# A change to a kernel

A Trainium2 kernel in Tile. Each change is traced through the code before it is run; then its result is given, and at the end why.

## The inputs

From the reference program:

~~~python
D_MODEL = 1024
BATCH = 1
SEQ = 1024
DEPTH = 1
DEC_BATCH = 1
DEC_SEQ = 256
PAST_LEN = 128
D_CONV = D_MODEL
CONV_WIDTH = 3
D_MLSTM = D_MODEL
N_MLSTM_HEADS = 4
HEAD_DIM = D_MLSTM // N_MLSTM_HEADS
CHUNK = 128
N_GATE_SLOTS = 4
D_IN = 4 * D_CONV + 5 * D_MLSTM + N_GATE_SLOTS * N_MLSTM_HEADS + 2 * D_MODEL
EPS = 1e-6
NEG_BIG = -1e30
kernel_name = "hybrid_conv_mlstm_bidir_encoder"
_drawn_inputs = setup_inputs
def setup_inputs(seed: int = 0) -> dict:
    key = jax.random.key(seed)
    ks = jax.random.split(key, 20)
    f32 = jnp.float32
    D = D_MODEL
    nrm = lambda k, shape, s: jax.random.normal(k, shape, f32) * s
    forget_base = 3.0 + jnp.linspace(0.0, 3.0, N_MLSTM_HEADS, dtype=f32)
    b_gates = jnp.stack([
        nrm(ks[0], (DEPTH, N_MLSTM_HEADS), 0.1),
        forget_base + nrm(ks[1], (DEPTH, N_MLSTM_HEADS), 0.1),
        nrm(ks[2], (DEPTH, N_MLSTM_HEADS), 0.1),
        forget_base + nrm(ks[3], (DEPTH, N_MLSTM_HEADS), 0.1),
    ], axis=1)
    return {
        "x_prompt": nrm(ks[4], (BATCH, SEQ, D), 1.0),
        "x_sample": nrm(ks[5], (DEC_BATCH, DEC_SEQ, D), 1.0),
        "c_prompt": nrm(ks[6], (BATCH, D), 1.0),
        "c_sample": nrm(ks[7], (DEC_BATCH, D), 1.0),
        "w_ada": nrm(ks[8], (DEPTH, D, 3 * D), 0.1 * D ** -0.5),
        "b_ada": nrm(ks[9], (DEPTH, 3 * D), 0.02),
        "norm_g": 1.0 + nrm(ks[10], (DEPTH, D), 0.02),
        "w_in": nrm(ks[11], (DEPTH, D, D_IN), D ** -0.5),
        "b_gates": b_gates,
        "conv_w": nrm(ks[12], (DEPTH, CONV_WIDTH, D_CONV), CONV_WIDTH ** -0.5),
        "conv_b": nrm(ks[13], (DEPTH, D_CONV), 0.02),
        "mh_norm_g": 1.0 + nrm(ks[14], (DEPTH, D_MLSTM), 0.02),
        "w_proj_conv": nrm(ks[15], (DEPTH, D_CONV, D), D_CONV ** -0.5),
        "w_proj_mlstm": nrm(ks[16], (DEPTH, D_MLSTM, D), D_MLSTM ** -0.5),
        "w_out": nrm(ks[17], (DEPTH, D, D), D ** -0.5),
        "final_norm_g": 1.0 + nrm(ks[18], (D,), 0.02),
    }
def setup_inputs(seed=0):
    import zlib
    import numpy as np
    out = dict(_drawn_inputs(seed))
    spreads = {}
    factors = {'b_ada': 6.929,
     'norm_g': 8.0,
     'b_gates': 4.101,
     'conv_b': 172.109,
     'mh_norm_g': 200.0,
     'w_proj_mlstm': 3.117,
     'final_norm_g': 22.149}
    for name, (base, spread) in spreads.items():
        noise = np.random.default_rng([zlib.crc32(name.encode()), seed]).standard_normal(out[name].shape)
        drawn = base * np.exp(spread * noise) if base else spread * noise
        out[name] = jnp.asarray(drawn.astype(out[name].dtype))
    for name, factor in factors.items():
        out[name] = (out[name] * factor).astype(out[name].dtype)
    return out
~~~

## The kernel

This version passes the check below. Parts that the changes do not touch are left out, as marked.

~~~python
from contextlib import ExitStack
from itertools import chain
import concourse.bass as bass
import concourse.tile as tile
from concourse import mybir
from concourse.masks import make_identity
from concourse._compat import with_exitstack
F32 = mybir.dt.float32
F32R = mybir.dt.float32r
AF = mybir.ActivationFunctionType
ALU = mybir.AluOpType
DRAM = bass.MemoryType.DRAM
PSUM = bass.MemoryType.PSUM
P = 128
# ... lines 15 to 17 left out
T = T0 + T1
NH = 4
HD = 256
NC = T // P
EPS = 1e-6
KSC = HD ** -0.5
# ... lines 24 to 28 left out
SEQS = [(0, 8), (8, 2)]
# ... lines 30 to 50 left out
    def buf(self, pool, shape, dt, tag, bufs, t=None):
        b = self.Buf(pool, shape, dt, tag, bufs, t)
        self.places.setdefault((id(pool), tag), []).append(b)
        return b
    def op(self, eng, us, f, r=(), w=(), after=(), low=False, slack=0.0):
        o = self.Op()
        o.eng, o.us, o.f, o.low, o.step, o.n, o.played, o.slack = eng, us, f, low, self.step, len(self.ops), False, slack
        o.before = set(after)
        for t in r:
            if t in self.writer:
                o.before.add(self.writer[t])
        for t in w:
            o.before.update(self.readers.get(t, ()))
            if t in self.writer:
                o.before.add(self.writer[t])
        for t in w:
            self.writer[t], self.readers[t] = o, []
        for t in r:
            if t not in w:
                self.readers.setdefault(t, []).append(o)
        o.before.discard(o)
        o.bufs = list(dict.fromkeys(b for t in (*r, *w) for b in (t if isinstance(t, tuple) else (t,)) if isinstance(b, self.Buf)))
        for b in o.bufs:
            b.users.append(o)
        self.ops.append(o)
        return o
# ... lines 77 to 79 left out
        after, count = {}, {}
# ... lines 81 to 161 left out
):
    nc = tc.nc
    V, A, G, PE = nc.vector, nc.scalar, nc.gpsimd, nc.tensor
# ... lines 165 to 174 left out
    const = ctx.enter_context(tc.tile_pool(name="const", bufs=1))
# ... lines 176 to 206 left out
    A.dma_start(rows[0:8, :], c_prompt.rearrange("a (r p) -> (a r) p", p=P))
    A.dma_start(rows[8:16, :], c_sample.rearrange("a (r p) -> (a r) p", p=P))
    A.dma_start(rows[RSH:RSH + 16, :], b_ada[0, 0:2 * D].rearrange("(r p) -> r p", p=P))
    A.dma_start(rows[RNG:RNG + 8, :], norm_g.rearrange("a (r p) -> (a r) p", p=P))
    A.dma_start(rows[RMH:RMH + 8, :], mh_norm_g.rearrange("a (r p) -> (a r) p", p=P))
    A.dma_start(rows[RCW:RCW + 24, :], conv_w.rearrange("a w (r p) -> (a w r) p", p=P))
    A.dma_start(rows[RCB:RCB + 8, :], conv_b.rearrange("a (r p) -> (a r) p", p=P))
# ... lines 214 to 222 left out
    gcol = const.tile([P, 4, 2, NH, NC], F32, name="gcol")
# ... lines 224 to 227 left out
    A.dma_start(b32[0:16, :], b_gates.rearrange("a s h -> (a s h)").rearrange("(x o) -> x o", o=1))
# ... lines 229 to 239 left out
    def split_w(pool, src, eng, shape=(P, 4, P)):
        wh = pool.tile(list(shape), F32R, tag="wh", name="wh")
        wl = pool.tile(list(shape), F32R, tag="wl", name="wl")
        A.copy(wh[:], src)
# ... lines 244 to 248 left out
    op, buf = board.op, board.buf
    hand = ctx.enter_context(ExitStack())
    hand.enter_context(tc.manual_schedule(engines={e.engine for e in (V, A, G, PE, nc.sync)}))
# ... lines 252 to 270 left out
    def split_op(src, r, shape=(P, 4, P)):
        wh, wl = (buf(wp, list(shape), F32R, nm, 4) for nm in ("wh", "wl"))
        op("ACT", .63, lambda: A.copy(wh[:], src()), r=r, w=[wh])
# ... lines 274 to 307 left out
    def both_parts(nm, src, ks=range(4)):
        for i in ks:
# ... lines 310 to 312 left out
            op("ACT", .73, lambda hi=hi, x=x: A.copy(hi(), x[:]), r=[(x, 0), (x, 1)], w=[bh])
# ... lines 314 to 319 left out
    def beginning():
# ... lines 321 to 331 left out
        def norm_x(cs):
            n, s = len(cs), slice(cs[0], cs[-1] + 1)
            sq = [("ssq", c) for c in cs]
            for c in cs:
                on_dve = c % 2 and c < 8
                (out, jt), (x, tok) = junks[on_dve], x_at[c]
                if on_dve:
                    op("DVE", 1.3, lambda c=c, x=x, out=out: V.tensor_tensor_reduce(
                        out=out(), in0=x(), in1=x(), op0=ALU.mult,
                        op1=ALU.add, scale=1.0, scalar=0.0, accum_out=ssq[:, c:c + 1]), r=[tok], w=[jt, ("ssq", c)])
                else:
                    op("ACT", 1.35, lambda c=c, x=x, out=out: A.activation(
                        out(), x(), AF.Square, bias=zero[:, 0:1], scale=1.0,
# ... lines 345 to 347 left out
            r, t = (const.tile([P, n], F32, name=f"{nm}{cs[0]}") for nm in ("rr", "rt"))
            op("ACT", .3, lambda: A.activation(r[:], ssq[:, s], AF.Sqrt, bias=zero[:, 0:1], scale=1.0), r=sq, w=[("rr", cs[0])])
# ... lines 350 to 355 left out
            op("DVE", 1.0, newton, r=[*sq, ("rr", cs[0])], w=[("rst", cs[0])])
            for c in cs:
                x, tok = x_at[c]
                op("DVE", .75, lambda c=c, x=x: V.tensor_scalar(out=x(), in0=x(), scalar1=rst[:, c:c + 1], scalar2=None,
                                                                op0=ALU.mult), r=[tok, ("rst", cs[0])], w=[tok])
        def turn_x(cs, kts):
            t0, tn = cs[0] * P, len(cs) * P
            l, smp = t0 // TH2, int(cs[0] > 7)
            for kt in kts:
                px = misc_buf()
                dst, d0 = xt[kt // 4, l][kt % 4], t0 % TH2
                def turn(px=px, kt=kt):
                    for j, c in enumerate(cs):
                        PE.transpose(px[:, j * P:(j + 1) * P], x_at[c][0]()[:, kt * P:(kt + 1) * P], ident[:])
                op("PE", .14 * len(cs), turn, r=[x_at[c][1] for c in cs], w=[px])
                sc, sh, tok = s1[:, kt, smp:smp + 1], shf[:, kt, smp:smp + 1], ("s1", kt // 4)
                if kt % 2 == (cs[0] in (3, 8)):
                    op("ACT", .37 + .1 * len(cs), lambda px=px, dst=dst, d0=d0, sc=sc, sh=sh: A.activation(
                        dst[:, d0:d0 + tn], px[:, :tn], AF.Identity, bias=sh, scale=sc), r=[px, tok], w=[(dst, int(d0 > 0))])
                else:
                    op("DVE", .39 + .1 * len(cs), lambda px=px, dst=dst, d0=d0, sc=sc, sh=sh: V.tensor_scalar(
# ... lines 377 to 379 left out
        op("ACT", 1.3, lambda: A.activation(ssq[:, 0:1], zero[:], AF.Sqrt, bias=zero[:, 0:1], scale=1.0), w=[("ssq", 0)])
# ... lines 381 to 392 left out
        def adaln(i):
# ... lines 394 to 406 left out
            for j in range(2):
                m, f = buf(cp, [P, 4, P], F32, "comb", 5), (V.tensor_copy, A.copy)[j]
# ... lines 409 to 432 left out
        for kt in lows:
            board.step = kt - 10
            for cs in GROUPS[:2]:
                turn_x(cs, [kt])
# ... lines 437 to 440 left out
        for kt in lows:
            board.step = kt - 2
            for cs in GROUPS[2:]:
                turn_x(cs, [kt])
        board.step = 2
        combine(B12, B12, B11)
        for kt in lows:
            board.step = -4 + kt
            for cs in GROUPS[:2]:
                turn_x(cs, [kt + 4])
            both_parts("b21", B21, [kt])
        for k in range(2, 12):
# ... lines 453 to 455 left out
            if k == 2:
                board.step = -6
                for kt in highs:
                    board.step = -6 + kt // 2 - 2
                    for cs in GROUPS[2:]:
                        turn_x(cs, [kt])
# ... lines 462 to 485 left out
    def tanh_half(out, in_):
        A.activation(out, in_, AF.Tanh, bias=zero[:, 0:1], scale=0.5)
# ... lines 488 to 502 left out
    class Strassen:
# ... lines 504 to 567 left out
        def e_11(self, acc):
# ... lines 569 to 571 left out
            op("ACT", .69, lambda: A.copy(two(p1()), acc[:, :, 0:TQ]), r=[acc], w=[p1.tok])
# ... lines 573 to 610 left out
    def go(k):
# ... lines 612 to 617 left out
        def mm(k_):
            wh, wl = w
            mh, ml = (MOV[mv][part][k_]() for part in range(2))
            for n, (st_, m_) in enumerate(((wh, mh), (wh, ml), (wl, mh))):
                for q in range(2):
                    PE.matmul(acc[:, q, 0:TQ], st_[:, k_, :], m_[:, q * TQ:(q + 1) * TQ],
                              start=k_ == 0 and n == 0, stop=k_ == 3 and n == 2)
        for k_ in range(4):
            op("PE", .84, lambda k_=k_: mm(k_), r=[*w, *((MOV_B[mv][part][k_]) for part in range(2))] + ([acc] if k_ else []),
# ... lines 627 to 644 left out
        to = {}
# ... lines 646 to 663 left out
    def conv_pairs(j):
        to = {}
# ... lines 666 to 699 left out
        def mul_cv(sl, last=False):
            def f(t):
                cv = Slice(to["cv"], sl)
                mul(cv, t)
                if last:
                    H = new_q()
                    op("ACT", .73, lambda: A.copy(H().bitcast(F32R), cv()), r=[cv.tok], w=[H.tok])
# ... lines 707 to 715 left out
    def by_tokens(dst, t, r0, l):
        vt = new_q()
        op("DVE", .85, lambda: V.transpose(vt(), t()), r=[t.tok], w=[vt.tok])
        for a in range(4):
            cs = slice(r0 + 32 * a, r0 + 32 * a + 32)
            store(80, dst[l * TH2:(l + 1) * TH2, cs].rearrange("(b i) j -> i b j", i=32),
                  lambda a=a: vt()[32 * a:32 * a + 32].rearrange("p (b j) -> p b j", j=32), [vt.tok])
    def head_pair(col, dst, h):
        def result(b, l):
            r0 = h * HD + b * P
# ... lines 726 to 731 left out
        return Strassen(col + h * HD, col + h * HD + P, result(0, 0), result(1, 0), result(0, 1), result(1, 1))
    def head_pairs(hs):
        return [head_pair(col, dst, h) for h in hs for col, dst in ((CK, kT_dr), (CV, None), (CQ, qT_dr))]
    pre_f, pre_i = (gcol[:, k].rearrange("p d h c -> p d (h c)") for k in range(2))
    def gate_inputs():
# ... lines 737 to 747 left out
        def gate_product(*terms):
            acc = buf(psX, [P, 2, 512], F32, "acc", 3)
            for i, (k0, mv) in enumerate(terms):
                def mm(i=i, k0=k0, mv=mv):
                    for k in range(4):
                        for n in range(2):
                            m = MOV[mv][n][k]()
                            for q in range(2):
                                PE.matmul(acc[0:32, q, 0:TQ], gw()[:, k0 + k, :], m[:, q * TQ:(q + 1) * TQ],
                                          start=i + k + n == 0, stop=i == len(terms) - 1 and k == 3 and n == 1)
                op("PE", 2.35, mm, r=[w, *MOV_B[mv][0], *MOV_B[mv][1]] + ([acc] if i else []), w=[acc], slack=2.0)
# ... lines 759 to 763 left out
        op("ACT", .69, lambda: A.activation(two(gb()[0:32, :]), head(first), AF.Identity, bias=b32[:, 0:1], scale=1.0),
# ... lines 765 to 784 left out
    def recurrences():
# ... lines 786 to 825 left out
        then("ACT", .4)(lambda: A.activation(e[:], e[:], AF.Exp, bias=zero[:, 0:1], scale=1.0))
# ... lines 827 to 887 left out
        def _():
            for (c0, n) in SEQS:
                for dst, src in ((d0, bl), (d1, sm)):
                    V.tensor_copy(hc(dst, 0)[:, :, c0 + 1:c0 + n], hc(src, 0)[:, :, c0:c0 + n - 1])
                    V.tensor_copy(hc(dst, 1)[:, :, c0:c0 + n - 1], hc(src, 1)[:, :, c0 + 1:c0 + n])
# ... lines 893 to 903 left out
        def kind(k):
            return gcol[:, k].rearrange("p d h c -> p d (h c)")
# ... lines 906 to 917 left out
        def _():
            for t, sc in ((kind(1), 1.0), (kind(2), -1.0), (kind(3), 1.0), (dv, 1.0)):
                A.activation(t, t, AF.Exp, bias=zero[:, 0:1], scale=sc)
# ... lines 921 to 948 left out
    def weights(i):
        gx = gcol[:, 0].rearrange("p d h c -> p d (h c)")
# ... lines 951 to 955 left out
        for d in range(2):
            for j in range(2):
                op("ACT", .39, lambda d=d, j=j: A.activation(abc()[:, d, j, :], abc()[:, d, j, :], AF.Exp,
                                                             bias=gx[:, d, 2 * i + j:2 * i + j + 1], scale=1.0),
# ... lines 960 to 993 left out
        advance(ends[n + 1])
    advance(ends[9])
    def first_y():
        res = []
        for n in range(2):
            res.append([buf(hp, [P, 4, TH2], F32R, ("b00", "b10")[n] + part, 1) for part in "HL"])
            for t, src in zip(res[-1], yc_dr):
                t.open = True
                for k in (0, 2):
                    load(640, lambda t=t, k=k: fp(t[:, k:k + 2]),
                         src[:].rearrange("(k p) t -> p k t", p=P)[:, 4 * n + k:4 * n + k + 2, 0:TH2], (), [(t, k)])
        return res
    third = {}
    for k in range(at[0], len(todo)):
        n, m = divmod(k - at[0], 7)
        board.step = k
        if n < KT and m == 0:
            third[n] = thirds(n)
        if n < KT and m == 6:
            third[n]()
        go(k)
    board.step = len(todo) - 4
    y_c = first_y()
    raws_c = [raw_tile() for _ in range(2)]
    for j, raw in enumerate(raws_c):
        load(512, lambda raw=raw: raw[:], wpc[:, 4 * j:4 * j + 4, 0:2 * P], (), [raw])
    board.step = len(todo) - 2
    ws_c = [[split_op(lambda raw=raw, m=m: raw[:, :, m * P:(m + 1) * P], [raw]) for raw in raws_c] for m in range(2)]
    for ws in ws_c:
        for w in ws:
            for b in w:
                b.open = True
    board.KB_US, board.FIRST = 385.0, 5.0
    board.play()
    board.KB_US, board.FIRST = Board.KB_US, Board.FIRST
    rstack.close()
    sstack.close()
    xstack.close()
    hstack.close()
    pstack.close()
    bstack = ctx.enter_context(ExitStack())
    psB = bstack.enter_context(tc.tile_pool(name="psB", bufs=3, space=PSUM))
    psM = bstack.enter_context(tc.tile_pool(name="psM", bufs=1, space=PSUM))
    thp = ctx.enter_context(tc.tile_pool(name="thp", bufs=3, side="right"))
    yq = ctx.enter_context(tc.tile_pool(name="yq", bufs=1))
    mstack = ctx.enter_context(ExitStack())
    qkv = mstack.enter_context(tc.tile_pool(name="qkv", bufs=1))
    def resident(shape, nm, n):
        res = []
        for pool, tag in ((yq, f"y{n}"), (qkv, f"o{n}")):
            res.append(buf(pool, shape, F32, tag, 1, pool.tile(shape, F32, tag=tag, name=nm)))
        return res
    qTs, kTs = resident([P, 2, T], "qT", 0), resident([P, 2, T], "kT", 1)
    vNs, kept = resident([P, NC, HD + 2], "vN", 2), resident([P, NC - 2, HD + 2], "kept", 3)
    ssqms, rstms = ([qkv.tile([P, NC], F32, name=f"{nm}{i}") for i in range(2)] for nm in ("ssqm", "rstm"))
    for i in range(2):
        G.memset(vNs[i][:, :, HD:HD + 1], 1.0)
        G.memset(vNs[i][:, :, HD + 1:HD + 2], 0.0)
    mp_ = mstack.enter_context(tc.tile_pool(name="ml", bufs=2))
    def slot(d, c):
        return c - (c > 7) if d else c - 1 - (c > 8)
    PIECES = ((0, 5), (5, 8), (8, 10))
    def piece(c):
        return 0 if c < 5 else 1 if c < 8 else 2
    def load_head(h, n, which="qkv"):
        i, (c0, c1) = h % 2, PIECES[n]
        hs, ts_ = slice(h * HD, (h + 1) * HD), slice(c0 * P, c1 * P)
        kb = 128 * (c1 - c0)
        if "v" in which:
            load(kb, lambda: vNs[i][:, c0:c1, 0:HD], v_dr[ts_, hs].rearrange("(c p) d -> p c d", p=P), (), [(vNs[i], n)], h > 0)
        for nm, t, src in (("q", qTs[i], qT_dr), ("k", kTs[i], kT_dr)):
            if nm in which:
                load(kb, lambda t=t: t[:, :, ts_], src[hs, ts_].rearrange("(b p) t -> p b t", p=P), (), [(t, n)], h > 0)
    class Sweep:
        def __init__(self, h, d, p):
            self.h, self.d, self.i, self.p, self.C = h, d, h % 2, p, None
            self.order, self.first, self.has_state, self.has_query = [], set(), set(), set()
            for c0, n in SEQS[::1 - 2 * d]:
                cs = list(range(c0, c0 + n))[::1 - 2 * d]
                self.order += cs
# ... lines 1074 to 1079 stand in the diff
            i, C = self.i, self.C
            pq = buf(psM, [P, 512], F32, "qc", 1)
# ... lines 1082 to 1093 stand in the diff
            op("ACT", .51, lambda: A.activation(wv[:], vNs[i][:, c, :], AF.Copy, bias=0.0,
                                                scale=gcol[:, 3, self.d, h, c:c + 1]), r=[(vNs[i], n)], w=[wv])
            pu = buf(psM, [P, 2, 512], F32, "u", 1)
            def mm():
                for db in range(2):
                    PE.matmul(pu[:, db, 0:HD + 2], k[:, db * P:(db + 1) * P], wv[:], start=True, stop=True)
            op("PE", .88, mm, r=[k, wv], w=[pu])
            C0 = self.C
            C1 = self.C = buf(mp_, [P, 2, HD + 2], F32, f"C{self.p}", 2)
            if c in self.first:
                op("DVE", .7, lambda: V.tensor_copy(C1[:], pu[:, :, 0:HD + 2]), r=[pu], w=[C1])
            else:
                op("DVE", .76, lambda: V.scalar_tensor_tensor(
                    out=C1[:], in0=C0[:], scalar=decay[:, self.d, h, c:c + 1], in1=pu[:, :, 0:HD + 2],
                    op0=ALU.mult, op1=ALU.add), r=[pu, C0], w=[C1])
    class Pairs:
        def __init__(self, h, g, d):
            self.h, self.i, self.g, self.d = h, h % 2, g, d
            self.abc = buf(mp_, [P, 2, 2, P], F32, "abc", 3)
            self.qcf = buf(mp_, [P, 2, HD + 2], F32, "qcf", 3)
            self.den, self.r = (buf(mp_, [P, 2, 2], F32, nm, 3) for nm in ("den", "r"))
            self.og = buf(mp_, [P, 2, 2 * P], F32, "og", 3)
            load(256, lambda: self.abc[:].rearrange("p d j s -> p (d j s)"), ex_dr[(h * NC + g) // 2], (),
                 [(self.abc, 0), (self.abc, 1)])
            load(256, lambda: self.og[:], og_dr[h * HD:(h + 1) * HD, g * P:(g + 2) * P].rearrange("(b p) t -> p b t", p=P),
                 (), [(self.og, 0), (self.og, 1)])
        def inter(self, c):
            return lambda: self.qcf[:, c - self.g, :], (self.qcf, c - self.g)
        @staticmethod
        def alone(d, c):
            c0, n = SEQS[c >= 8]
            return c == (c0 + n - 1 if d else c0)
        def scores(self, c):
            i, j, h, g = self.i, c - self.g, self.h, self.g
            abc, den, r, qcf = self.abc, self.den, self.r, self.qcf
            tsl = slice(c * P, (c + 1) * P)
            pS = buf(psB, [P, 512], F32, "misc", 3)
            def mm():
                for kd in range(2):
                    PE.matmul(pS[:, 0:P], qTs[i][:, kd, tsl], kTs[i][:, kd, tsl], start=kd == 0, stop=kd == 1)
            op("PE", .45, mm, r=[(qTs[i], piece(c)), (kTs[i], piece(c))], w=[pS])
            def weigh(d):
                inter = 0.0
                if not self.alone(d, c):
                    inter = qcf[:, j, HD:HD + 1] if d == self.d else kept[i][:, slot(d, c), HD:HD + 1]
                V.tensor_tensor_reduce(out=abc[:, d, j, :], in0=pS[:, 0:P], in1=abc[:, d, j, :], op0=ALU.mult,
                                       op1=ALU.add, scale=KSC, scalar=inter, accum_out=den[:, j, d:d + 1])
            for d in (1 - self.d, self.d):
                tok = [] if self.alone(d, c) else [(qcf, j) if d == self.d else (kept[i], c)]
                op("DVE", .43, lambda d=d: weigh(d), r=[pS, (abc, j)] + tok, w=[(den, j, d), (abc, j)])
        def factors(self):
            den, r, h, g = self.den, self.r, self.h, self.g
            def f():
                V.scalar_tensor_tensor(out=r[:], in0=den[:], scalar=-1.0,
                                       in1=gcol[:, 2, :, h, g:g + 2].rearrange("p d j -> p j d"),
                                       op0=ALU.mult, op1=ALU.max)
                V.tensor_tensor(out=r[:], in0=r[:], in1=den[:], op=ALU.max)
                V.reciprocal(r[:], r[:])
            op("DVE", .6, f, r=[(den, j, d) for j in range(2) for d in range(2)], w=[r])
        def values(self, c):
            i, j = self.i, c - self.g
            abc, r, qcf = self.abc, self.r, self.qcf
            Pt, Ps = (buf(mp_, [P, P], F32, nm, 2) for nm in ("Pt", "Ps"))
            op("ACT", .39, lambda: A.activation(Pt[:], abc[:, 0, j, :], AF.Copy, bias=0.0, scale=r[:, j, 0:1]),
               r=[r, (abc, j)], w=[Pt])
            op("DVE", .46, lambda: V.scalar_tensor_tensor(out=Pt[:], in0=abc[:, 1, j, :], scalar=r[:, j, 1:2], in1=Pt[:],
                                                          op0=ALU.mult, op1=ALU.add), r=[r, (abc, j), Pt], w=[Pt])
            pT = buf(psB, [P, 512], F32, "misc", 3)
            op("PE", .15, lambda: PE.transpose(pT[:, 0:P], Pt[:], ident[:]), r=[Pt], w=[pT])
            op("ACT", .27, lambda: A.copy(Ps[:], pT[:, 0:P]), r=[pT], w=[Ps])
            pv = buf(psB, [P, 512], F32, "misc", 3)
            op("PE", .5, lambda: PE.matmul(pv[:, :HD], Ps[:], vNs[i][:, c, :HD], start=True, stop=True),
               r=[Ps, (vNs[i], piece(c))], w=[pv])
            d, dk = self.d, 1 - self.d
            fresh = not self.alone(d, c)
            def one():
                V.scalar_tensor_tensor(out=qcf[:, j, :HD], in0=qcf[:, j, :HD], scalar=r[:, j, d:d + 1], in1=pv[:, :HD],
                                       op0=ALU.mult, op1=ALU.add)
            def two_():
                V.scalar_tensor_tensor(out=qcf[:, j, :HD], in0=kept[i][:, slot(dk, c), :HD], scalar=r[:, j, dk:dk + 1],
                                       in1=qcf[:, j, :HD] if fresh else pv[:, :HD], op0=ALU.mult, op1=ALU.add)
# ... lines 1175 to 1178 left out
            junk = buf(mp_, [P, HD], F32, "junk", 1)
            op("ACT", .7, lambda: A.activation(junk[:], qcf[:, j, :HD], AF.Square, bias=zero[:, 0:1], scale=1.0,
                                               accum_out=ssqms[i][:, c:c + 1]), r=[(qcf, j)], w=[junk, ("ssq", i, c)])
        def finish(self):
# ... lines 1183 to 1185 left out
            r, t = (buf(mp_, [P, 2], F32, nm, 2) for nm in ("rs_r", "rs_t"))
            op("DVE", .18, lambda: V.tensor_scalar(out=sv, in0=sv, scalar1=1.0 / HD, scalar2=EPS, op0=ALU.mult, op1=ALU.add),
               r=sq, w=sq)
            op("ACT", .3, lambda: A.activation(r[:], sv, AF.Sqrt, bias=zero[:, 0:1], scale=1.0), r=sq, w=[r])
# ... lines 1190 to 1196 left out
            for j in range(2):
                hm = (lambda j=j: qcf[:, j, :HD])
                op("ACT", .46, lambda hm=hm, j=j: A.activation(hm(), hm(), AF.Copy, bias=0.0, scale=rv[:, j:j + 1]),
                   r=[(qcf, j), ("rstm", i, g)], w=[(qcf, j)])
            for db in range(2):
# ... lines 1202 to 1209 left out
                r0 = h * HD + db * P
# ... lines 1211 to 1229 left out
    class Filler:
# ... lines 1231 to 1235 left out
                b.open = False
        def load_w(self, m):
            m4 = m % 4
            raws = self.raws[m] = [buf(wp, [P, 4, 2 * P], F32, "raw", 3) for _ in range(2)]
            for j, raw in enumerate(raws):
                load(512, lambda raw=raw: raw[:], wpc[:, 4 * j:4 * j + 4, 2 * m4 * P:(2 * m4 + 2) * P], (), [raw])
        def split(self, i):
            self.ws[i] = []
            for raw in self.raws[i // 2]:
                wh, wl = (buf(wp, [P, 4, P], F32R, nm, 4) for nm in ("wh", "wl"))
                src = (lambda raw=raw: raw[:, :, i % 2 * P:(i % 2 + 1) * P])
                op("ACT", .63, lambda wh=wh, src=src: A.copy(wh[:], src()), r=[raw], w=[wh])
                op("POOL", 1.36, lambda wh=wh, wl=wl, src=src: G.tensor_tensor(out=wl[:], in0=src(), in1=fp(wh[:]),
                                                                               op=ALU.subtract), r=[raw, wh], w=[wl])
                self.ws[i].append((wh, wl))
        def load_y(self, b):
            t0 = HBS[b][0]
            self.y[b] = []
            for n in range(2):
                self.y[b].append([buf(hp, [P, 4, TH2], F32R, ("b00", "b10")[n] + part, 1) for part in "HL"])
                for t, src in zip(self.y[b][-1], yc_dr):
                    for k in (0, 2):
                        load(640, lambda t=t, k=k: fp(t[:, k:k + 2]),
                             src[:].rearrange("(k p) t -> p k t", p=P)[:, 4 * n + k:4 * n + k + 2, t0:t0 + TH2], (), [(t, k)], True)
        def unit(self, after):
            u = self.at
            if u == len(self.units):
                return
            self.at += 1
            b, n, q = self.units[u]
            i = u // 2
            if q == 0:
                if 0 < i < 2 * KT - 1:
                    self.split(i + 1)
                if i % 2 == 0 and i < 2 * KT - 2:
                    self.load_w(i // 2 + 1)
                if i == KT:
                    self.load_y(1)
                t0 = HBS[b][0]
                self.th[i] = buf(thp, [P, TH2], F32, "th", 3)
                load(320, lambda i=i: self.th[i][:], th_dr[n * P:(n + 1) * P, t0:t0 + TH2], (), [(self.th[i], 0), (self.th[i], 1)])
            acc = buf(psM, [P, 512], F32, "acc", 2)
            y, ws, th = self.y[b], self.ws[i], self.th[i]
            qs = slice(q * TQ, (q + 1) * TQ)
            def mm(part):
                for kt in range(2 * part, 2 * part + 2):
                    wh, wl = (w[:, kt % 4, :] for w in ws[kt // 4])
                    yH, yL = (t[:, kt % 4, qs] for t in y[kt // 4])
                    PE.matmul(acc[:, :TQ], wh, yH, start=kt == 0, stop=False)
                    PE.matmul(acc[:, :TQ], wh, yL, start=False, stop=False)
                    PE.matmul(acc[:, :TQ], wl, yH, start=False, stop=kt == KT - 1)
            for part in range(4):
                ops = [*ws[part // 2], *((t, part % 2 * 2) for t in y[part // 2])]
                op("PE", .88, lambda part=part: mm(part), r=ops + ([acc] if part else []), w=[acc], low=u >= 18,
                   after=after if part == 0 else ())
            op("DVE", .48, lambda: times_1p(th[:, qs], th[:, qs], acc[:, :TQ]), r=[acc, (th, q)], w=[(th, q)])
            if q == 1:
                t0 = HBS[b][0]
                op("SP", 320, lambda: dma(zc_dr[n * P:(n + 1) * P, t0:t0 + TH2], th[:]), r=[(th, 0), (th, 1)], w=[("zc", n, b)])
    def first_ym(n):
        y = [buf(yq, [P, 4, TH2], F32R, f"y{2 * n + part}", 1) for part in range(2)]
        v = ym_dr[:].rearrange("(k p) t -> p k t", p=P)
        for k in range(4):
            raw = buf(thp, [P, TH2], F32, "th", 3)
            kt = 4 * n + k
            load(320, lambda raw=raw, kt=kt: raw[:], v[:, kt, TH2:T], [("ym", kt // 2, g, kt % 2) for g in (4, 6, 8)], [raw])
            op("ACT", .8, lambda raw=raw, k=k: A.copy(y[0][:, k], raw[:]), r=[raw], w=[(y[0], k)])
            op("DVE", .9, lambda raw=raw, k=k: V.tensor_tensor(out=y[1][:, k], in0=raw[:], in1=fp(y[0][:, k]),
                                                               op=ALU.subtract), r=[raw, (y[0], k)], w=[(y[1], k)])
        return y
    fills = Filler()
    PACE = [min(4 + s, 12) if s < 10 else 12 + (s - 9) * 4 // 7 if s < 17 else 16 if s < 21 else min(17 + (s - 21) * 13 // 28, 30) if s < 50 else 32
            for s in range(10 * NH + 15)]
    one, two_ = ([Sweep(h, (h < 2) ^ p, p) for h in range(NH)] for p in range(2))
    prs = {}
    def second(s):
        h, i = divmod(s - 10, 10)
        return (h, two_[h].order[i], i) if 0 <= h < NH else (None, None, None)
    DOWN, UP = (2, 1, 0), (0, 1, 2)
    for s in range(10 * NH + 15):
        board.step = s
        if s == 0:
            fills.unit(())
            load_head(0, 2, "v")
        h, c, i = second(s - 3)
        if h is not None and h + 2 < NH and c in (5, 7, 9):
            load_head(h + 2, (5, 7, 9).index(c))
        h, i = divmod(s, 10)
        mark = len(board.ops)
        if h < NH:
            c, d = one[h].order[i], one[h].d
            one[h].query(c, lambda h=h, c=c, d=d: kept[h % 2][:, slot(d, c), :], (kept[h % 2], c))
            one[h].state(c)
# ... lines 1329 to 1335 stand in the diff
        if h is not None:
            g = c - c % 2
            if i % 2 == 0:
                prs[h, g] = Pairs(h, g, two_[h].d)
            two_[h].query(c, *prs[h, g].inter(c))
            two_[h].state(c)
            prs[h, g].scores(c)
            if i % 2:
                prs[h, g].factors()
        h, c, i = second(s - 2)
        if h is not None:
            prs[h, c - c % 2].values(c)
        h, c, i = second(s - 4)
# ... lines 1349 to 1355 stand in the diff
            fills.unit(after)
        if s == 45:
            ym0 = [first_ym(0)]
    ym0.append(first_ym(1))
    board.play()
    ym0 = [[[b.t for b in y] for y in ym0]]
    hand.close()
    mstack.close()
    bstack.close()
    yr = ctx.enter_context(tc.tile_pool(name="yr", bufs=1, side="right"))
    def load_y(src, t0):
        v = src[:].rearrange("(k p) t -> p k t", p=P)
        res = []
        for n in range(2):
            yH, yL = (yq.tile([P, 4, TH2], F32R, tag=f"y{2 * n + part}", name="y") for part in range(2))
            for k in range(0, 4, 2):
                raw = yr.tile([P, 2, TH2], F32, tag="yraw", name="yraw")
                dma(raw[:], v[:, 4 * n + k:4 * n + k + 2, t0:t0 + TH2])
                A.copy(yH[:, k:k + 2], raw[:])
                V.tensor_tensor(out=yL[:, k:k + 2], in0=raw[:], in1=fp(yH[:, k:k + 2]), op=ALU.subtract)
            res.append((yH, yL))
        return res
    psD = ctx.enter_context(tc.tile_pool(name="psD", bufs=8, space=PSUM))
    wo_p = ctx.enter_context(tc.tile_pool(name="wo", bufs=2))
    ep = ctx.enter_context(tc.tile_pool(name="ep", bufs=2))
    mgp = ctx.enter_context(tc.tile_pool(name="mgp", bufs=1))
    gbc = [mgp.tile([P, D], F32, name=f"gbc{s}") for s in range(2)]
    fng = mgp.tile([P, D], F32, name="fng")
    def acc_d():
        return psD.tile([P, 512], F32, tag="acc", name="accd")
    def merge(t0, y, mH, mL):
        for n, q, acc in proj_y(wpm, y, acc_d):
            if q == 0:
                th = thp.tile([P, TH2], F32, tag="th", bufs=3, name="th")
                zc = ep.tile([P, TH2], F32, tag="zc", name="zc")
                dma(th[:], th_dr[D + n * P:D + (n + 1) * P, t0:t0 + TH2])
                dma(zc[:], zc_dr[n * P:(n + 1) * P, t0:t0 + TH2])
            qs = slice(q * TQ, (q + 1) * TQ)
            times_1p(th[:, qs], th[:, qs], acc[:, :TQ])
            V.tensor_tensor(out=th[:, qs], in0=th[:, qs], in1=zc[:, qs], op=ALU.add)
            mh, ml = (m[n // 4][:, n % 4, qs] for m in (mH, mL))
            A.copy(mh, th[:, qs])
            V.tensor_tensor(out=ml, in0=th[:, qs], in1=fp(mh), op=ALU.subtract)
    def finish(c0, last, mH, mL):
        n5 = range(TH2 // P)
        ob = mgp.tile([P, 5, D], F32, tag="ob", name="ob")
        ssq = ep.tile([P, 5, 2], F32, tag="ssq", name="ssq")
        ms = ep.tile([P, 5], F32, tag="ms", name="ms")
        for j in n5:
            dma(ob[:, j, :], x_rows(c0 + j))
        def product_o(pd, half, ws, j):
            ts_ = slice(j * P, (j + 1) * P)
            for k in range(4):
                kt = 4 * half + k
                sH, sL = mH[half][:, k, ts_], mL[half][:, k, ts_]
                PE.matmul(pd, sH, ws[0][:, k, :], start=kt == 0, stop=False)
                PE.matmul(pd, sH, ws[1][:, k, :], start=False, stop=False)
                PE.matmul(pd, sL, ws[0][:, k, :], start=False, stop=kt == KT - 1)
        def residual(pd, j, n2):
            ns = slice(n2 * 512, (n2 + 1) * 512)
            t = ep.tile([P, 4 * P], F32, tag="t", name="t")
            V.tensor_tensor(out=t[:], in0=pd, in1=gbc[0 if c0 + j < 8 else 1][:, ns], op=ALU.mult)
            V.tensor_tensor(out=ob[:, j, ns], in0=ob[:, j, ns], in1=t[:], op=ALU.add)
            A.activation(t[:], ob[:, j, ns], AF.Square, bias=zero[:, 0:1], scale=1.0,
                         accum_out=ssq[:, j, n2:n2 + 1])
            G.tensor_tensor(out=ob[:, j, ns], in0=ob[:, j, ns], in1=fng[:, ns], op=ALU.mult)
        def part_sums():
            V.tensor_scalar(out=ms[:], in0=ssq[:, :, 0], scalar1=1.0 / D, scalar2=EPS, op0=ALU.mult, op1=ALU.add)
        def norm_out(j0, j1):
            n, js = j1 - j0, slice(j0, j1)
            v, r, t = ms[:, js], *(ep.tile([P, n], F32, tag=f"n{i}", name=f"n{i}")[:] for i in range(2))
            V.scalar_tensor_tensor(out=v, in0=ssq[:, js, 1], scalar=1.0 / D, in1=v, op0=ALU.mult, op1=ALU.add)
            A.activation(r, v, AF.Sqrt, bias=zero[:, 0:1], scale=1.0)
            V.reciprocal(r, r)
            if n == 1:
                V.scalar_tensor_tensor(out=t, in0=r, scalar=r, in1=v, op0=ALU.mult, op1=ALU.mult)
            else:
                V.tensor_tensor(out=t, in0=r, in1=r, op=ALU.mult)
                V.tensor_tensor(out=t, in0=t, in1=v, op=ALU.mult)
            V.tensor_scalar(out=t, in0=t, scalar1=-0.5, scalar2=1.5, op0=ALU.mult, op1=ALU.add)
            V.tensor_tensor(out=r, in0=t, in1=r, op=ALU.mult)
            for j in range(j0, j1):
                rj = r[:, j - j0:j - j0 + 1]
                if last and j == 4:
                    hs = slice(0, D // 2), slice(D // 2, D)
                    V.tensor_scalar(out=ob[:, j, hs[0]], in0=ob[:, j, hs[0]], scalar1=rj, scalar2=None, op0=ALU.mult)
                    A.activation(ob[:, j, hs[1]], ob[:, j, hs[1]], AF.Copy, bias=0.0, scale=rj)
                    for cs in hs:
                        dma(y_rows(c0 + j)[:, cs], ob[:, j, cs])
                else:
                    V.tensor_scalar(out=ob[:, j, :], in0=ob[:, j, :], scalar1=rj, scalar2=None, op0=ALU.mult)
                    dma(y_rows(c0 + j), ob[:, j, :])
        def weights_o(n2, half):
            wh, wl = (wo_p.tile([P, 4, 4 * P], F32R, tag=nm, name=nm) for nm in ("wh", "wl"))
            for m in range(2):
# ... lines 1451 to 1453 left out
                A.copy(wh[:, :, ms_], raw[:])
# ... lines 1455 to 1510 left out
~~~

## The check

Each version is built for the chip and then run in the instruction-level simulator with its race detector on. The run must end, and the outputs must be finite and agree with the reference within bounds. A version can fail by a data race, a semaphore race, a deadlock, NaN or inf, wrong values, a read of memory that it has not written, or a refusal by the build. The simulator fills memory that was never written with NaN and refuses most reads of bytes that still belong to an earlier tile. Tile gives a tile its slot at its first write; tiles of one tag take their slots in the order in which the code first writes them, while other ready work may be reordered; a deadlock over slots is found when the kernel is built.

## Change 1, to the kernel above

~~~diff
--- before.py
+++ after.py
@@ -1074,6 +1074,8 @@
                 self.has_state.update(cs[:-1])
                 self.has_query.update(cs[1:])
                 self.first.add(cs[0])
+                if n == 2:
+                    self.short = cs
         def query(self, c, dst, tok):
             if c not in self.has_query:
                 return
@@ -1082,12 +1084,30 @@
             def mm():
                 for kd in range(2):
                     PE.matmul(pq[:, 0:HD + 2], qTs[i][:, kd, c * P:(c + 1) * P], C[:, kd, :], start=kd == 0, stop=kd == 1)
-            op("PE", .88, mm, r=[(qTs[i], piece(c)), C], w=[pq])
+            if c == self.short[1]:
+                w, c0 = self.w, self.short[0]
+                op("PE", .46, lambda: PE.matmul(pq[:, 0:HD + 2], w[:, 0:P], vNs[i][:, c0, :], start=True, stop=True),
+                   r=[w, (vNs[i], piece(c0))], w=[pq])
+            else:
+                op("PE", .88, mm, r=[(qTs[i], piece(c)), C], w=[pq])
             op("ACT", .47, lambda: A.activation(dst(), pq[:, 0:HD + 2], AF.Copy, bias=0.0,
                                                 scale=gcol[:, 1, self.d, self.h, c:c + 1]), r=[pq], w=[tok])
+        def crossed(self, c):
+            i, t = self.i, self.short[1]
+            pu, self.w = buf(psM, [P, 2, 512], F32, "u", 1), buf(mp_, [P, HD + 2], F32, "wv", 4)
+            w = self.w
+            def mm():
+                for kd in range(2):
+                    PE.matmul(pu[:, 0, 0:P], kTs[i][:, kd, c * P:(c + 1) * P], qTs[i][:, kd, t * P:(t + 1) * P],
+                              start=kd == 0, stop=kd == 1)
+            op("PE", .45, mm, r=[(kTs[i], piece(c)), (qTs[i], piece(t))], w=[pu])
+            op("ACT", .29, lambda: A.activation(w[:, 0:P], pu[:, 0, 0:P], AF.Copy, bias=0.0,
+                                                scale=gcol[:, 3, self.d, self.h, c:c + 1]), r=[pu], w=[w])
         def state(self, c):
             if c not in self.has_state:
                 return
+            if c == self.short[0]:
+                return self.crossed(c)
             i, n, h = self.i, piece(c), self.h
             k, wv = buf(mp_, [P, HD], F32, "k", 6), buf(mp_, [P, HD + 2], F32, "wv", 4)
             load(128, lambda: k[:], kn_dr[c * P:(c + 1) * P, h * HD:(h + 1) * HD], (), [k])
@@ -1329,7 +1349,7 @@
         if s == 0:
             fills.unit(())
             for n in DOWN:
-                load_head(0, n, "q" if n == 2 else "qv")
+                load_head(0, n, "qk" if n == 2 else "qv")
             fills.unit(())
             fills.unit(())
         h, c, i = second(s)
@@ -1349,7 +1369,7 @@
         if h is not None and i % 2 == 0:
             prs[h, c - c % 2].finish()
         if s in (3, 5):
-            for h, n in ((0, 0), (1, 2), (1, 1)) if s == 3 else ((1, 0), (0, 1), (0, 2)):
+            for h, n in ((0, 0), (1, 2), (1, 1)) if s == 3 else ((1, 0), (0, 1)):
                 load_head(h, n, "qkv" if h else "k")
         after = [o for o in board.ops[mark:] if o.eng == "PE"][:1]
         while fills.at < PACE[s]:
~~~

### Trace

1. The diff, hunk by hunk.
- Hunk 1, `Sweep.__init__`: stores `self.short = cs` for the sequence with `n == 2`. No buffer.
- Hunk 2a, `query`: for `c == self.short[1]`, one matmul `w[:, 0:P]` by `vNs[i][:, c0, :]` into `pq` (psM, tag "qc") replaces q times C.
- Hunk 2b, new `crossed`: takes `pu` (psM, tag "u", 1 slot) and `w` (mp_, tag "wv", 4 slots), multiplies `kTs` by `qTs`, and ScalarE scales into `w[:, 0:P]`.
- Hunk 2c, `state`: returns early through `crossed` for `short[0]`, dropping the `k` load, `wv`, the update matmul and `C1`.
- Hunk 3: at `s == 0`, piece 2 of head 0 loads "qk" instead of "q".
- Hunk 4: `(0, 2)` leaves the `s == 5` tuple.

2. The short sequence by hand. `SEQS = [(0, 8), (8, 2)]`.
- d = 0: order 0..7, 8, 9; `short = [8, 9]`.
- d = 1: order 9, 8, 7..0; `short = [9, 8]`.

`has_state` holds `cs[:-1]`, so `short[0]` has state and is in `first`. `has_query` holds `cs[1:]`, so `short[1]` has a query. Is `self.w` set before `query` reads it? Each step calls `query(c)` and then `state(c)`. `state(short[0])` runs one step before `query(short[1])` in both orders, so the name exists.

3. Arithmetic. With c = `short[0]` and t = `short[1]`, the old path forms `wv[s,e] = g[s]·v[s,e]` with `g = gcol[:, 3, d, h, c]`. Since c is in `first`, `C[d,e] = Σ_s k[s,d]·wv[s,e]` with no decay. The query is `Σ_d q[t,d]·C[d,e]`.

In the new path `matmul(pu, kTs[c], qTs[t])` gives lhsT.T @ rhs, so `pu[s,t] = Σ_d k[s,d]·q[t,d]` over kd = 0, 1, with partitions s of chunk c. The scale `gcol[:, 3, self.d, self.h, c:c + 1]` is per partition s, the same column as before. Then `pq[t,e] = Σ_s w[s,t]·v[s,e]`.

This is the same triple sum reassociated, including the ones column at `HD` and the zero column at `HD + 1`. Does `kTs` carry the same scale as `kn_dr`? `scores` applies `scale=KSC` to raw `qTs`·`kTs`. The `result` body that stores `kT_dr` and `kn_dr` (lines 726 to 731) is left out. The printed `state` applies no factor to `k`, and `gcol[:, 3]` and `gcol[:, 1]` serve both paths alike. The printed lines show no mismatch.

4. The removed `C1`. Does a later step read a state that was not made?
- d = 0: `self.C` stays the state of chunk 6. Chunk 9 takes the new branch and has no state, so C is not read again.
- d = 1: `self.C` is `None` through chunks 9 and 8. `query(8)` binds `C = None` but uses it only in the `else` branch. Chunk 7 has no query and is in `first`, so it does `tensor_copy` with `r=[pu]`. Chunk 6 reads that C.

No orphan read arises.

5. Loads of head 0. `one[0]` has d = `(h < 2) ^ 0` = 1. At s = 0 it calls `crossed(9)`, which reads `(kTs[0], 2)` and `(qTs[0], 2)`. Are their writers recorded earlier? `mark` and the `query`/`state` calls end near old line 1328, and the `load_head(0, n, "qk" ...)` block stands after them, from line 1329. So at s = 0 the `op` for `crossed(9)` is recorded before the loads of q and k piece 2.

Only `load_head(0, 2, "v")` comes earlier, at the top of the loop. That was enough for the old `state(9)`, which needed `vNs` piece 2 and loaded its own `k`.

6. What `op` does with that order. For reads: `if t in self.writer: o.before.add(...)`. The tokens `(kTs[0], 2)` and `(qTs[0], 2)` have no writer yet, so the matmul gets no predecessor, and it is appended to `self.readers`. When the loads are recorded, `o.before.update(self.readers.get(t, ()))` puts the crossed matmul in front of them. This holds provided `load` passes its token list as `w`. Its body is left out, but `load(..., (), [(t, n)], h > 0)` places the token where every other call places the written buffer, and `scores` reads exactly these tokens. The board therefore plays the matmul first and the two DMAs after it, on every schedule.

7. Which bytes does it read? `kTs[0][:, kd, 1152:1280]` and `qTs[0][:, kd, 1024:1152]` for kd = 0, 1. These tiles come from `pool.tile(shape, ...)` in `resident`, pool `yq`, tags "y0" and "y1". The `G.memset` lines touch `vNs` only. Every load of head 0's q and k stands later: piece 2 depends on the matmul. Pieces 1 and 0 of q, columns 0 to 1023, do not depend on it and could be played earlier, but they do not cover columns 1024 to 1151. k pieces 0 and 1 come at s = 3 and 5 and likewise stop at column 1023. The matmul reads columns that nothing has written under these tiles. No cycle forms: the matmul needs only the "u" slot, which is free at s = 0.

8. Other heads, briefly.
- `one[1]` (d = 1) calls `crossed(9)` at s = 10; `(1, 2)` loads "qkv" at s = 3, so writers exist.
- Heads 2 and 3 have d = 0 in `one`, reaching chunk 8 at s = 28 and 38. `two_[0]` has d = 0, so chunk 9 has i = 9, s = 19, and `second(s - 3)` loads piece 2 of head 2 at s = 22; head 3 follows at 32. Both are in time.
- `two_[0]` runs `crossed(8)` at s = 18 and `query(9)` at 19, both before the reload at 22. The read tokens order the reload after them.
- `two_[2]` (d = 1) calls `crossed(9)` at s = 30, after the load at 22.

9. Slots and operands. `w` is held for one step, during which the other sweep takes at most two "wv" buffers; four slots suffice. `pu` is released after the ScalarE read, and only `w[:, 0:P]`, which is written, gets read. `pu[:, 0, 0:128]` and `pq[:, 0:258]` each lie within one bank of 512 fp32 columns, and each group opens with `start`. All matmul operands are fp32 in SBUF. No new tag is added, and the new "u" and "wv" tiles have the shapes and slots of the old ones, so space does not grow. Hunk 4 is balanced by hunk 3: k piece 2 is still loaded once, ahead of `scores` from s = 10.

10. Weighing. The algebra, slots and heads 1 to 3 close. The fault of steps 5 to 7 is certain: the first crossed matmul of head 0 is ordered ahead of the loads that fill its operands. It is not a race, since the write follows the read in a fixed order. The `yq` and `qkv` pools open after earlier stacks close, so the bytes probably belong to earlier tiles and the read is refused. NaN flowing onward, or a build refusal for a tile read before its first write, are the alternatives. The forecast is a read of unwritten or stale memory.

Verdict before the run: it reads memory that it has not written, or goes out of bounds (chance of passing: 8 in 100).

### Result

The version read memory that it had not written, or went out of bounds.

~~~text
RuntimeError: Attempt to read data for sbuf tensor kT_11825 (id: 1278) accessed memory that's potentially conflicting with
  - xt_1066 (line 45, id: 142)
~~~

## Trying a fix

Steps 5 to 7 found it: the read of `kT_11825` (id 1278) fits `crossed(9)` at `s == 0`, on bytes that still belong to `xt_1066` (id 142). Piece 2 of head 0's q and k must be recorded before `state(c)`, beside the early "v" load.

~~~diff
--- before.py
+++ after.py
@@ -1337,5 +1337,5 @@
         if s == 0:
             fills.unit(())
-            load_head(0, 2, "v")
+            load_head(0, 2, "qkv")
         h, c, i = second(s - 3)
         if h is not None and h + 2 < NH and c in (5, 7, 9):
@@ -1349,6 +1349,6 @@
         if s == 0:
             fills.unit(())
-            for n in DOWN:
-                load_head(0, n, "qk" if n == 2 else "qv")
+            for n in DOWN[1:]:
+                load_head(0, n, "qv")
             fills.unit(())
             fills.unit(())
~~~

The loads now register as writers of `(qTs[0], 2)` and `(kTs[0], 2)` before `crossed(9)`, so its matmul waits for them. Each piece is still loaded once, and no tile or slot is added. Later heads load piece 2 at steps 3, 22 and 32, ahead of their crossed products. What remains is the earlier first write of `kT` over old bytes, and any fault in the new product that the refused read hid. Both look small. Chance of passing: 88 in 100.

The patched version passed the check.

The run confirms that recording the q and k loads of piece 2 ahead of `state(c)` removes the refused read, and that no second fault stood behind it within this check; the patched version was not run on a chip. The patch cures the fault and keeps the whole reassociated product. It gives up only the later place of those two loads in the recorded order.

## Why change 1 failed

The rule comes from `op`: a read waits only for a writer already recorded. Before the change the late load was safe: `state(9)` read only `vNs` piece 2 and its own `k`, and q piece 2 was first read by `query(8)` at s = 1.

By the code, a chip would be harmed too (not run). Products of stale bytes would pass through `w` and `pq` into `kept[0]` slot 7, and so into head 0, chunk 8.

The trace in hindsight. Step 5 decided the case, and steps 6 and 7 followed it to the read.

Step 6 rested on the left-out body of `load`, and so did the fix; that the patched version passed agrees with `load` recording its token as written. Step 3 rested on the left-out `result` body; the patched version, which keeps `crossed`, settles the scale of `kTs` within the bounds of the check. Step 10 guessed that the bytes belonged to an earlier tile; the message confirms it and excludes NaN or a build refusal as the first failure. The trace named no second fault, and the run of the patched version showed none.

To carry over. Where dependencies are recorded in program order, as in `op`, a change that gives a step new operands needs every trip checked, the first and those after a reload included: the writer of the value that each token should hold must already be recorded, or that write is ordered behind the read.
